# Moving the transposes of the updated residual columns (first three groups of the output and down projections) from TensorE to VectorE block transposes with a DRAM round trip

A Trainium2 kernel in raw Bass, reviewed for correctness before it was run.

## The reference

~~~python
import jax, jax.numpy as jnp
from jax import lax
import numpy as np
D_MODEL = 2048
BATCH = 1
SEQ = 256
DEPTH = 1
CHUNK = 64
D_PLE = 256
FOX_HEAD_DIM = 64
FOX_WIDTH = D_MODEL // 2
FOX_HEADS = FOX_WIDTH // FOX_HEAD_DIM
Q_BLOCK = 128
SSD_HEAD_DIM = 64
SSD_WIDTH = D_MODEL // 2
SSD_HEADS = SSD_WIDTH // SSD_HEAD_DIM
SSD_GROUPS = 2
SSD_STATE = 128
SSD_CONV = 4
SSD_CONV_DIM = SSD_WIDTH + 2 * SSD_GROUPS * SSD_STATE
MIX_WIDTH = FOX_WIDTH + SSD_WIDTH
IN_SPLITS = [
    FOX_WIDTH,
    FOX_WIDTH,
    FOX_WIDTH,
    FOX_HEADS,
    SSD_WIDTH,
    SSD_GROUPS * SSD_STATE,
    SSD_GROUPS * SSD_STATE,
    SSD_WIDTH,
    SSD_HEADS,
]
IN_COLS = int(sum(IN_SPLITS))
D_FF = 5632
FFN_CONV = 3
EPS = 1e-6
kernel_name = "hybrid_fox_ssd_convffn_ple"
def rmsnorm(u, w):
    uf = u.astype(jnp.float32)
    y = uf * lax.rsqrt(jnp.mean(uf * uf, axis=-1, keepdims=True) + EPS)
    return (y * w.astype(jnp.float32)).astype(u.dtype)
def causal_dwconv(u, w, b):
    K = w.shape[0]
    S = u.shape[1]
    up = jnp.pad(u, ((0, 0), (K - 1, 0), (0, 0)))
    return sum(up[:, k:k + S] * w[k] for k in range(K)) + b
def fox_attention(q, k, v, f_logit, b_f):
    Bsz, S, _ = q.shape
    H, Dh = FOX_HEADS, FOX_HEAD_DIM
    scale = Dh ** -0.5
    qh = q.reshape(Bsz, S, H, Dh).transpose(0, 2, 1, 3).astype(jnp.float32)
    kh = k.reshape(Bsz, S, H, Dh).transpose(0, 2, 1, 3).astype(jnp.float32)
    vh = v.reshape(Bsz, S, H, Dh).transpose(0, 2, 1, 3).astype(jnp.float32)
    log_f = jax.nn.log_sigmoid(f_logit.astype(jnp.float32) + b_f.astype(jnp.float32))
    c = jnp.cumsum(log_f, axis=1).transpose(0, 2, 1)
    n_blk = S // Q_BLOCK
    q_blk = qh.reshape(Bsz, H, n_blk, Q_BLOCK, Dh).transpose(2, 0, 1, 3, 4)
    c_blk = c.reshape(Bsz, H, n_blk, Q_BLOCK).transpose(2, 0, 1, 3)
    k_pos = jnp.arange(S)
    def one_block(args):
        qb, cb, i = args
        s = jnp.einsum('bhqd,bhkd->bhqk', qb, kh) * scale
        s = s + cb[..., :, None] - c[..., None, :]
        q_pos = i * Q_BLOCK + jnp.arange(Q_BLOCK)
        mask = k_pos[None, :] <= q_pos[:, None]
        s = jnp.where(mask[None, None], s, -jnp.inf)
        pr = jax.nn.softmax(s, axis=-1)
        return jnp.einsum('bhqk,bhkd->bhqd', pr, vh)
    out = lax.map(one_block, (q_blk, c_blk, jnp.arange(n_blk)))
    out = out.transpose(1, 0, 3, 2, 4).reshape(Bsz, S, H * Dh)
    return out.astype(q.dtype)
def ssd_mixer(xs, Bm, Cm, z, dt_raw, conv_w, conv_b, dt_bias, A_log, D_skip, norm_w):
    Bsz, S, _ = xs.shape
    H, P, G, N, L = SSD_HEADS, SSD_HEAD_DIM, SSD_GROUPS, SSD_STATE, CHUNK
    nc = S // L
    xbc = jnp.concatenate([xs, Bm, Cm], axis=-1)
    xbc = jax.nn.silu(causal_dwconv(xbc, conv_w, conv_b))
    xs, Bm, Cm = jnp.split(xbc, [SSD_WIDTH, SSD_WIDTH + G * N], axis=-1)
    xc = xs.astype(jnp.float32).reshape(Bsz, nc, L, H, P)
    Bc = Bm.astype(jnp.float32).reshape(Bsz, nc, L, G, N)
    Cc = Cm.astype(jnp.float32).reshape(Bsz, nc, L, G, N)
    dt = jax.nn.softplus(dt_raw.astype(jnp.float32) + dt_bias.astype(jnp.float32))
    A = -jnp.exp(A_log.astype(jnp.float32))
    dtc = dt.reshape(Bsz, nc, L, H)
    a_cum = jnp.cumsum(dtc * A, axis=2)
    rep = H // G
    Bh = jnp.repeat(Bc, rep, axis=3)
    Ch = jnp.repeat(Cc, rep, axis=3)
    causal = jnp.tril(jnp.ones((L, L), dtype=bool))
    seg = a_cum[:, :, :, None, :] - a_cum[:, :, None, :, :]
    decay = jnp.exp(jnp.where(causal[None, None, :, :, None], seg, -jnp.inf))
    CB = jnp.einsum('bclgn,bcsgn->bcgls', Cc, Bc)
    CB = jnp.repeat(CB, rep, axis=2)
    y_diag = jnp.einsum('bchls,bclsh,bcsh,bcshp->bclhp', CB, decay, dtc, xc)
    decay_to_end = jnp.exp(a_cum[:, :, -1:, :] - a_cum)
    states = jnp.einsum('bcshn,bcsh,bcsh,bcshp->bchpn', Bh, decay_to_end, dtc, xc)
    chunk_decay = jnp.exp(a_cum[:, :, -1, :])
    def step(h, inp):
        st, dec = inp
        return h * dec[..., None, None] + st, h
    h0 = jnp.zeros((Bsz, H, P, N), jnp.float32)
    _, h_prev = lax.scan(step, h0, (states.transpose(1, 0, 2, 3, 4), chunk_decay.transpose(1, 0, 2)))
    h_prev = h_prev.transpose(1, 0, 2, 3, 4)
    y_off = jnp.einsum('bclhn,bchpn,bclh->bclhp', Ch, h_prev, jnp.exp(a_cum))
    y = y_diag + y_off + D_skip.astype(jnp.float32)[:, None] * xc
    y = y.reshape(Bsz, S, H * P)
    y = y * jax.nn.silu(z.astype(jnp.float32))
    return rmsnorm(y, norm_w).astype(xs.dtype)
def setup_inputs(seed: int = 0) -> dict:
    key = jax.random.key(seed)
    ks = jax.random.split(key, 24)
    f32 = jnp.float32
    def nrm(k, shape, scale):
        return jax.random.normal(k, shape, f32) * scale
    def gain(k, shape):
        return 1.0 + 0.05 * jax.random.normal(k, shape, f32)
    dt0 = jnp.exp(jax.random.uniform(ks[8], (DEPTH, SSD_HEADS), f32,
                                     np.log(1e-3).astype(np.float32), np.log(1e-1).astype(np.float32)))
    dt_bias = dt0 + jnp.log(-jnp.expm1(-dt0))
    return {
        "x": jax.random.normal(ks[0], (BATCH, SEQ, D_MODEL), f32),
        "p": jax.random.normal(ks[1], (DEPTH, BATCH, SEQ, D_PLE), f32),
        "mix_norm_w": gain(ks[2], (DEPTH, D_MODEL)),
        "w_in": nrm(ks[3], (DEPTH, D_MODEL, IN_COLS), D_MODEL ** -0.5),
        "fox_forget_bias": jax.random.uniform(ks[4], (DEPTH, FOX_HEADS), f32, 1.0, 4.0),
        "ssd_conv_w": nrm(ks[5], (DEPTH, SSD_CONV, SSD_CONV_DIM), SSD_CONV ** -0.5),
        "ssd_conv_b": nrm(ks[6], (DEPTH, SSD_CONV_DIM), 0.02),
        "ssd_dt_bias": dt_bias,
        "ssd_A_log": jnp.log(jax.random.uniform(ks[7], (DEPTH, SSD_HEADS), f32, 1.0, 16.0)),
        "ssd_D": gain(ks[9], (DEPTH, SSD_HEADS)),
        "ssd_norm_w": gain(ks[10], (DEPTH, SSD_WIDTH)),
        "w_out": nrm(ks[11], (DEPTH, MIX_WIDTH, D_MODEL), MIX_WIDTH ** -0.5),
        "ffn_norm_w": gain(ks[12], (DEPTH, D_MODEL)),
        "w_gate_up": nrm(ks[13], (DEPTH, D_MODEL, 2 * D_FF), D_MODEL ** -0.5),
        "ffn_conv_w": nrm(ks[14], (DEPTH, FFN_CONV, D_FF), FFN_CONV ** -0.5),
        "ffn_conv_b": nrm(ks[15], (DEPTH, D_FF), 0.02),
        "w_down": nrm(ks[16], (DEPTH, D_FF, D_MODEL), D_FF ** -0.5),
        "ple_norm_w": gain(ks[17], (DEPTH, D_MODEL)),
        "w_ple_gate": nrm(ks[18], (DEPTH, D_MODEL, D_MODEL), D_MODEL ** -0.5),
        "w_ple_proj": nrm(ks[19], (DEPTH, D_PLE, D_MODEL), D_PLE ** -0.5),
        "final_norm_w": gain(ks[20], (D_MODEL,)),
    }
def reference(x, p, mix_norm_w, w_in, fox_forget_bias, ssd_conv_w, ssd_conv_b, ssd_dt_bias,
              ssd_A_log, ssd_D, ssd_norm_w, w_out, ffn_norm_w, w_gate_up, ffn_conv_w,
              ffn_conv_b, w_down, ple_norm_w, w_ple_gate, w_ple_proj, final_norm_w):
    split_idx = [int(v) for v in np.cumsum(IN_SPLITS)[:-1]]
    for i in range(DEPTH):
        h = rmsnorm(x, mix_norm_w[i])
        u = h @ w_in[i]
        q, k, v, f_logit, xs, Bm, Cm, z, dt_raw = jnp.split(u, split_idx, axis=-1)
        y_fox = fox_attention(q, k, v, f_logit, fox_forget_bias[i])
        y_ssd = ssd_mixer(xs, Bm, Cm, z, dt_raw, ssd_conv_w[i], ssd_conv_b[i], ssd_dt_bias[i],
                          ssd_A_log[i], ssd_D[i], ssd_norm_w[i])
        x = x + jnp.concatenate([y_fox, y_ssd], axis=-1) @ w_out[i]
        h = rmsnorm(x, ffn_norm_w[i])
        g, up = jnp.split(h @ w_gate_up[i], [D_FF], axis=-1)
        g = causal_dwconv(g, ffn_conv_w[i], ffn_conv_b[i])
        x = x + (jax.nn.silu(g) * up) @ w_down[i]
        h = rmsnorm(x, ple_norm_w[i])
        gate = jax.nn.sigmoid(h @ w_ple_gate[i])
        x = x + gate * (p[i] @ w_ple_proj[i])
    return rmsnorm(x, final_norm_w)
_drawn_inputs = setup_inputs
def setup_inputs(seed=0):
    import zlib
    import numpy as np
    out = dict(_drawn_inputs(seed))
    spreads = {}
    factors = {'ssd_conv_b': 3.428, 'ffn_conv_b': 6.964, 'ple_norm_w': 8.0}
    for name, (base, spread) in spreads.items():
        noise = np.random.default_rng([zlib.crc32(name.encode()), seed]).standard_normal(out[name].shape)
        drawn = base * np.exp(spread * noise) if base else spread * noise
        out[name] = __import__('jax').numpy.asarray(drawn.astype(out[name].dtype))
    for name, factor in factors.items():
        out[name] = (out[name] * factor).astype(out[name].dtype)
    return out
~~~

## The kernel before

This version passed the check below.

Parts that the change does not touch are left out, as marked.

~~~python
from contextlib import ExitStack
import concourse.bass as bass
from concourse import mybir
F32 = mybir.dt.float32
F32R = mybir.dt.float32r
BF16 = mybir.dt.bfloat16
ALU = mybir.AluOpType
ACT = mybir.ActivationFunctionType
AX_X = mybir.AxisListType.X
P = 128
EPS = 1e-6
MASKED = -1e30
RING = 4
CHUNK = 1024
COLS = 512
MT = COLS // P
HALF = COLS // 2
CONV_STEPS = 7
GATE_STEPS = 8
Z_STEPS = 3
def build(nc, x, p, mix_norm_w, w_in, fox_forget_bias, ssd_conv_w, ssd_conv_b, ssd_dt_bias, ssd_A_log,
          ssd_D, ssd_norm_w, w_out, ffn_norm_w, w_gate_up, ffn_conv_w, ffn_conv_b, w_down, ple_norm_w,
          w_ple_gate, w_ple_proj, final_norm_w, out):
    _, T, D = x.shape
    TT = T // P
    KD = D // P
    DP = p.shape[3]
    H = fox_forget_bias.shape[1]
    W = ssd_norm_w.shape[1]
    HD = W // H
    WT = W // P
    CW = ssd_conv_w.shape[2]
    GN = (CW - W) // 2
    G = GN // P
    CT = CW // P
    F = ffn_conv_w.shape[2]
    FT = F // P
    KC = ssd_conv_w.shape[1]
    KF = ffn_conv_w.shape[1]
    assert T == 256 and TT == 2 and DP == 2 * P and HD == 64 and KC == 4 and KF == 3 and G == 2
    NU = F // (2 * P)
    KU = KD // 2
# ... lines 43 to 55 left out
    SET_A, SET_B, SET_C, SET_D = (2, 3), (4, 5), (0, 1), (6, 7)
    KP = KD // 2
# ... lines 58 to 69 left out
    OUT_SETS, DOWN_SETS = (SET_B, SET_A, SET_C, SET_D), (SET_C, SET_A, SET_B, SET_D)
# ... lines 71 to 76 left out
    KDN = FT // 2
    NDN = D // COLS
    n_ple = n_down + NDN * KDN
    PROJ_AT = 6
    GATE_BANKS, PROJ_BANKS = (SET_C, SET_A), SET_B
# ... lines 82 to 88 left out
    X_PIECES = [(0, 1), (1, 2)] + [(a, a + 2) for a in range(2, KD // 2, 2)]
# ... lines 90 to 93 left out
    with ctx:
        def sb(name, shape, dt=F32):
            return ctx.enter_context(nc.sbuf_tensor(name, shape, dt))
        def sem(name):
            return ctx.enter_context(nc.semaphore(name))
# ... lines 99 to 127 left out
        ROWS_AHEAD = 4
# ... lines 129 to 150 left out
        ssd_rows_dram = nc.dram_tensor("ssd_rows_dram", [H, 3 * P], F32)
        fox_rows_dram = nc.dram_tensor("fox_rows_dram", [H, T], F32)
        ssd_spread = at("ssd_spread", [P, ROWS_AHEAD, 3 * P], offset=79 * K1)
        sel_f = at("sel_f", [P, 2 * H])
        mask, causal = at("mask", [P, 3 * P]), at("causal", [P, 3 * P], offset=30 * K1 + 512)
        dt_tok = at("dt_tok", [P, TT, 2 * H])
        cum_tok = at("cum_tok", [P, TT, 2 * H])
        d_all, d_pairs = at("d_all", [P, H]), at("d_pairs", [P, WT])
        neg_max = at("neg_max", [P, H, TT])
        row_sum = at("row_sum", [P, H, TT])
        row_inv = at("row_inv", [P, H, TT])
        y_sum = at("y_sum", [P, T])
        y_rms = y_sum
        x_squares = at("x_squares", [P, D], offset=0)
        ptok = at("ptok", [P, TT, DP], offset=56 * K1)
        par_rows = at("par_rows", [P, 3, P], offset=58 * K1)
        mix_rows = at("mix_rows", [KD, P], offset=60 * K1)
        scan_keep, cum = at("scan_keep", [2 * H, T], offset=64 * K1), at("cum", [2 * H, T], offset=65 * K1)
        fd_raw = at("fd_raw", [4 * H, T], offset=66 * K1)
        fdt = at("fdt", [P, 6, TT, 2 * H], offset=70 * K1)
        bias_tok, a_tok = (at(n, [P, 2 * H], offset=70 * K1 + (12 + i) * 8 * H) for i, n in enumerate(("bias_tok", "a_tok")))
        idle_in = at("idle_in", [P, COLS], BF16, offset=72 * K1)
        mixHi, mixLo = at("mixHi", [P, KD, T], F32R, 0), at("mixLo", [P, KD, T], F32R, 16 * K1)
# ... lines 174 to 190 left out
        ps = ctx.enter_context(nc.psum_tensor("ps", [P, 8, 512], F32))
# ... lines 192 to 203 left out
        gain_landed, gain_turned, gain_copied = sem("gain_landed"), sem("gain_turned"), sem("gain_copied")
        par_landed, p_landed = sem("par_landed"), sem("p_landed")
        tables_loaded, idle_in_made = sem("tables_loaded"), sem("idle_in_made")
        x_landed = [sem(f"x_landed{j}") for j in range(len(X_PIECES))]
        fd_landed, small_landed, alog_landed = sem("fd_landed"), sem("small_landed"), sem("alog_landed")
        pool_step, consts_made, masks_made = sem("pool_step"), sem("consts_made"), sem("masks_made")
        par_turned, par_copied, p_turned, p_hi_made, p_lo_made = map(
            sem, ("par_turned", "par_copied", "p_turned", "p_hi_made", "p_lo_made"))
        x_turned, x_new = sem("x_turned"), sem("x_new")
        h_hi_made, h_lo_made = sem("h_hi_made"), sem("h_lo_made")
        x_squared, x_summed, root_made, rms_col_made, rms_spread, rms_made = map(
            sem, ("x_squared", "x_summed", "root_made", "rms_col_made", "rms_spread", "rms_made"))
        rms_placed = sem("rms_placed")
        dve_evac = sem("dve_evac")
        part_made, part_added, qk_scaled, qk_landed, conv_first = map(
            sem, ("part_made", "part_added", "qk_scaled", "qk_landed", "conv_first"))
        conv_step, silu_made = sem("conv_step"), sem("silu_made")
        xs_turned, xdt_made, xdt_hi_made, xdt_lo_made = map(sem, ("xs_turned", "xdt_made", "xdt_hi_made", "xdt_lo_made"))
        cb_ready, cb_copied = sem("cb_ready"), sem("cb_copied")
# ... lines 223 to 247 left out
        block = ctx.enter_context(nc.Block())
        def load_chunk(sp, n, src, q=0):
            if n >= RING:
                sp.wait_ge(w_lo_made, n + RING * q - RING + 1)
# ... lines 252 to 277 left out
        def chunk_of(g, c):
            k = CHUNK // g.cols
            return g.view[:, k * c:k * c + k, g.col:g.col + g.cols]
        def multiply_by_pass(pe, n, tiles, bank_of, hi_made, lo_made, turn=None):
            def one_pass(parts_, part):
                for i, k, m, start, stop in tiles:
# ... lines 284 to 289 left out
            pe.wait_ge(*hi_made)
            pe.wait_ge(h_hi_made, top_k + 1)
            one_pass(w_hi, 0)
            pe.wait_ge(h_lo_made, top_k + 1)
            one_pass(w_hi, 1)
            if turn is not None:
# ... lines 296 to 298 left out
        def multiply_wide(pe, n, both_of, bank_of, first, last, q=0):
            pe.wait_ge(w_lo_made, n + RING * q + 1)
            tiles = CHUNK // P
            for i in range(tiles):
# ... lines 303 to 307 left out
                mm = pe.matmul(ps[:, bank_of[m], :], hi, both.rearrange("p b t -> p (b t)"),
                               start=False, stop=last and k == tiles // len(bank_of) - 1, skip_group_check=True)
            return mm.then_inc(w_used, 1)
        def pair_tiles(first, last):
            return [(kk, m, first and kk == 0, last and kk == 1) for kk in range(2) for m in range(MT)]
        WIDE_BANKS = ((0, 1, 2, 3), (4, 5, 6, 7))
        def turned_x(norm, k):
            if norm == 0:
                bank, turn = X_BANKS[(k // 2) % len(X_BANKS)], k // 2
            else:
                bank = (OUT_SETS, DOWN_SETS)[norm - 1][k // MT][k % MT // 2]
                turn = KD // 2 + NDN * (norm - 1) + k // MT
            return ps[:, bank, k % 2 * T:(k % 2 + 1) * T], turn + 1
        def multiply_group(pe, n, g, c, only=(0, 1)):
            opHi, opLo = {"h": (hHi, hLo), "mix": (mixHi, mixLo), "p": (pHi, pLo)}[g.operand]
            first, last = c == 0, c == g.chunks - 1
            if g.wide:
                return multiply_wide(pe, n, lambda k: h_parts[:, 4 * c + k, :, :], g.banks, first, last)
            pe.wait_ge(w_lo_made, n + 1)
            order = [(kk, t) for t in range(TT) for kk in range(2)] if last else [(kk, t) for kk in range(2) for t in range(TT)]
            for i, (kk, t) in enumerate(order):
                if t not in only:
                    continue
# ... lines 331 to 334 left out
                pe.matmul(dst, a, lo, start=False, stop=False)
                mm = pe.matmul(dst, b, hi, start=False, stop=last and kk == 1)
                if g.name[:2] == "pg" and last and i == 1:
                    mm.then_inc(gate_first, 1)
            if n < n_last or (last and only == (1,)):
                mm.then_inc(w_used, 1)
        evacuated = {"q0": (dve_evac, 1)} | {n: (part_added, i + 1) for i, n in enumerate(wide_names)}
        evacuated |= {f"v{i}": (v_lo_made, TT * (i + 1)) for i in range(2)}
        NORM = KD // 2
        evacuated |= {f"o{i}": (h_lo_made, KD + MT * (i + 1)) for i in range(NDN)}
        evacuated |= {f"dn{i}": (h_lo_made, 2 * KD + MT * (i + 1)) for i in range(NDN)}
        part_freed = {n: (conv_step, CONV_STEPS * i + 1) for i, n in enumerate(n for n in wide_names if n[0] in "bx")}
        qk_names = [n for n in wide_names if n[0] in "qk"]
        part_freed |= {n: (qk_landed, 32 * (i + 1)) for i, n in enumerate(qk_names)}
        part_freed |= {n: (z_scaled, i + 1) for i, n in enumerate(n for n in wide_names if n[0] == "z")}
        def part_of(g):
            i = wide_names.index(g.name)
            return conv_out[:, i % 2, :, :] if g.name[0] == "z" else (sumsq, sq)[i % 2][:, :, :]
        def conv_channel(u):
            return WT + 2 * u if u < 2 else 2 * (u - 2)
# ... lines 355 to 357 left out
            for b in banks:
                if b in bank_user:
                    s, val = bank_user[b]
                    waits[s.name] = (s, max(val, waits.get(s.name, (s, 0))[1]))
                bank_user[b] = evacuated[name]
            for s, val in waits.values():
                pe.wait_ge(s, val)
        LEAD = 3
        TURN_AFTER = 2
        end = {g.name: done[g.name] for g in in_groups + out_groups}
        end |= {n[:-1]: done[n] for n in wide_names if n[-1] == "b"}
        pe_after, act_after, dve_after = {}, {}, {}
        def after(table, n, what, *args):
            table.setdefault(n, []).append((what, args))
        def plan():
            def all_after(n, name, *args):
                after(pe_after, n, name, *args)
                after(act_after, n + LEAD, name, *args)
                after(dve_after, n + LEAD, name, *args)
            all_after(end["q0"] + 1, "stats0")
            for g in in_groups:
# ... lines 379 to 426 left out
            for b in range(WT // 2):
                n = end["z1"] + 7 + b + LEAD
                after(dve_after, n, "scale_ssd", b)
                after(act_after, n + 1, "split_ssd", b)
                after(dve_after, n + 2, "split_ssd", b)
            for g in ("o0", "o1", "o2"):
                i = int(g[1])
                after(act_after, end[g] + LEAD, "leave_out", i)
                after(dve_after, end[g] + LEAD, "leave_out", i)
                all_after(end[g] + TURN_AFTER, "turn_out", i)
        plan()
        SQUARE_X_AT = (4, 6)
        SPREAD1_AT = 4
        U_IN, U_TAPS, U_SILU, U_ACT, U_HI, U_LO = LEAD, LEAD + 1, LEAD + 2, LEAD + 3, LEAD + 4, LEAD + 4
        assert U_LO < KU
        GROUP = KP + 1
        SIG_AT, MUL_AT, ADD_AT, SQUARE_AT, GAIN_AT = (GROUP - 1 + LEAD + j for j in (0, 1, 4, 5, 6))
        def run(table, n, steps):
            for name, args in table.get(n, ()):
                if name in steps:
                    steps[name](*args)
        def flush(table, n, steps):
            for m in sorted(k for k in table if k >= n):
                run(table, m, steps)
        S_BANKS = (0, 1, 7)
        TURN_BANK, SPARE_BANK = 6, 7
        X_BANKS = (0, 1, 6, 7)
        XS_BANKS = (0, 1, 6, 7)
# ... lines 455 to 457 left out
        def _(sp):
            as_rows = lambda a: a.rearrange("(r p) -> r p", p=P)
            x_v = x[0].rearrange("(t p) n -> p t n", p=P)
            for j, (a, b) in enumerate(X_PIECES):
                cols = slice(2 * a * P, 2 * b * P)
                sp.dma_start(xtok[:, :, cols], x_v[:, :, cols]).then_inc(x_landed[j], 16)
                if j == 0:
                    sp.dma_start(w_raw[:, 0, 0:COLS], win_v[:, 0, front[0][0].col:front[0][0].col + COLS]).then_inc(first_landed, 16)
# ... lines 466 to 481 left out
                param_rows(0, row, src, n)
                row += n
            load_chunk(sp, RING + 3, chunk_of(*front[RING + 3]))
            for i in range(KC):
                param_rows(1, i * CT, ssd_conv_w[0, i], CT)
            load_chunk(sp, RING + 4, chunk_of(*front[RING + 4]))
            param_rows(1, KC * CT, ffn_conv_w[0, 0], FT)
            param_rows(2, 0, ffn_conv_w[0, 1], FT)
            param_rows(2, FT, ffn_conv_w[0, 2], FT)
            for n in range(RING + 5, len(front)):
                load_chunk(sp, n, chunk_of(*front[n]))
            gu = wgu_v.rearrange("p k (a n) -> p k a n", a=2)
            for j in range(2):
                for k in range(KU):
                    load_unit_chunk(sp, n_ffn + j * KU + k, gu[:, 2 * k:2 * k + 2, :, j * 2 * P:(j + 1) * 2 * P])
            with sp.Fori(0, NU // 2 - 1) as i:
                for j in range(2):
                    for k in range(KU):
                        load_unit_chunk(sp, n_ffn + (2 + j) * KU + k,
                                        gu[:, 2 * k:2 * k + 2, :, bass.ds(i * (4 * P) + (2 + j) * 2 * P, 2 * P)],
                                        i * (2 * KU // RING))
            for g in range(NDN):
                n0 = n_down + g * KDN
                cols = slice(g * COLS, (g + 1) * COLS)
                for c in range(2):
                    load_chunk(sp, n0 + c, wdn_v[:, 2 * c:2 * c + 2, cols])
                with sp.Fori(0, KDN // RING) as q:
                    for j in range(RING):
                        load_chunk(sp, n0 + 2 + j, wdn_v[:, bass.ds(q * (2 * RING) + 2 * (2 + j), 2), cols], q)
            for i, (g, c) in enumerate(tail):
                load_chunk(sp, n_ple + i, chunk_of(g, c))
                if i == RING:
                    sp.dma_start(gain_fin[:, :], final_norm_w.rearrange("(a n) -> a n", a=1).to_broadcast([P, D])).then_inc(gain_fin_landed, 16)
            out_v = out[0].rearrange("(t p) n -> p t n", p=P)
            for t in range(TT):
                for i in range(NDN // 2):
                    for finished, j in ((out_final, NDN // 2 + i), (out_final_act, i)):
                        sp.wait_ge(finished, t * (NDN // 2) + i + 1)
                        cols = slice(j * COLS, (j + 1) * COLS)
                        sp.dma_start(out_v[:, t, cols], xtok[:, t, cols]).then_inc(stored, 16)
            sp.wait_ge(stored, 16 * TT * NDN)
        @block.gpsimd
        def _(pool):
# ... lines 525 to 528 left out
            def linked():
                pool.wait_ge(pool_step, steps[0])
            def select(dst, src, keep, fill, base, per_partition, per_column, n):
                return pool.affine_select(out=dst, in_=src, compare_op=keep, fill=fill, base=base,
# ... lines 533 to 576 left out
            FERRIED_BEFORE = {ROWS_AHEAD: ("k0a", "k0b"), 7: ("q1a",), 10: ("q1b",), 13: ("k1a",), H: ("k1b",)}
# ... lines 578 to 609 left out
        def _(pe):
# ... lines 611 to 720 left out
            STATE_ORDER = ((probT_hi, 2 * HD, 1), (probT_lo, HD, 1), (probT_lo, HD, 0), (probT_hi, 2 * HD, 0))
            VALUE_ORDER = ((probT_hi, 2 * HD, 0), (probT_hi, 2 * HD, 1), (probT_lo, HD, 1), (probT_lo, HD, 0))
            def fox(i):
# ... lines 724 to 743 left out
                if i < H:
# ... lines 745 to 759 left out
                    pe.matmul(ps[:, bank, P:3 * P], queries[:, at_, P:T], keys[:, k, :],
                              start=False, stop=True, skip_group_check=True).then_inc(s_ready, 1)
            def ssd(i):
                if i >= 2:
                    h = i - 2
# ... lines 765 to 773 left out
                    mm.then_inc(yo_ready, 1)
            def turn_xs(half):
                pe.wait_ge(silu_made, 4 + 2 * half)
                if half == 0:
# ... lines 778 to 782 left out
                for t in range(TT):
                    for j in range(WT // 2):
                        mm = pe.transpose(ps[:, XS_BANKS[TT * half + t], j * P:(j + 1) * P],
                                          xsT[:, WT // 2 * half + j, t * P:(t + 1) * P], ident[:, :])
                    mm.then_inc(xs_turned, 1)
            def gate_norm():
                pe.wait_ge(y_squared, 1)
                pe.wait_ge(y_made, H)
                pe.matmul(ps[:, SPARE_BANK, 0:T], ones[:, :], sumsq[:, 0, :], start=True, stop=True).then_inc(y_sums_made, 1)
            steps = dict(turn_par=turn_par, stats0=stats0, fd=fd, turn_fd=turn_fd, turn_falls=turn_falls, cums=cums, cb=cb, fox=fox,
                         ssd=ssd, turn_xs=turn_xs, gate_norm=gate_norm, turn_out=turn_out)
            for n, (g, c) in enumerate(front):
                if c == 0:
                    wait_banks(pe, g.name, g.banks)
                    if g.name == "o2":
                        pe.wait_ge(y_made, H)
                    if g.name == "o3":
                        pe.wait_ge(mix_lo_made, WT)
                if g.name == "bca" and c == 0:
                    pe.wait_ge(gain_copied, 1)
# ... lines 803 to 812 left out
            for j in range(2):
                for k in range(KU):
                    if j == 0:
                        if k == 0:
                            for name in ("o1", "o2"):
                                pe.wait_ge(*evacuated[name])
                        pe.wait_ge(h_lo_made, KD + 2 * k + 2)
                    elif k == 0:
                        pe.wait_ge(rms_made, 2)
                        pe.wait_ge(*evacuated["o3"])
                    ffn_chunk(n_ffn + j * KU + k, k, j)
                    if j == 0 and k == TURN_AFTER - 1:
                        turn_out(NDN - 1)
                    if j == 0 and k == SPREAD1_AT:
                        pe.wait_ge(*evacuated["o0"])
                        spread_placed(1, OUT_SETS[0][0])
            with pe.Fori(0, NU // 2 - 1) as i:
# ... lines 830 to 834 left out
            for g in range(NDN):
                n0 = n_down + g * KDN
                def chunk(j):
# ... lines 838 to 841 left out
                    for kk, t in order:
# ... lines 843 to 847 left out
                        mm = pe.matmul(dst, b, hi, start=False, stop=last and kk == 1)
                    return mm.then_inc(w_used, 1)
                if g < 3:
                    pe.wait_ge(ffn_out, NU + g // 2)
                pe.wait_ge(ffn_lo, NU - 2 if g == 0 else NU)
                for j in range(KDN):
                    if g == 0 and j == KDN - RING:
                        pe.wait_ge(ffn_lo, NU)
                    chunk(j)
                    if g > 0 and j == TURN_AFTER - 1:
                        turn_down(g - 1)
            for n, (g, c) in enumerate(tail):
                i = n // GROUP
                if g.name[:2] == "pg" and c == 0:
                    if i < 2:
                        pe.wait_ge(*evacuated[f"dn{i}"])
                    else:
                        pe.wait_ge(ple_sig, TT * (i - 1))
                if g.name[:2] == "pp":
                    if i == 0:
                        pe.wait_ge(*evacuated["dn2"])
                    else:
                        pe.wait_ge(ple_mul, TT * i)
                if g.name == "pg0":
                    pe.wait_ge(h_lo_made, 2 * KD + 2 * c + 2)
                multiply_group(pe, n_ple + n, g, c, (0, 1) if i < NDN - 1 or g.name[:2] == "pp" else (0,))
                if n == TURN_AFTER - 1:
                    turn_down(NDN - 1)
            for n, (g, c) in enumerate(tail):
                if n >= len(tail) - GROUP and g.name[:2] == "pg":
                    multiply_group(pe, n_ple + n, g, c, (1,))
        @block.scalar
        def _(act):
            def copy(dst, src, scale=1.0):
                return act.activation(dst, src, ACT.Copy, scale=scale)
            def make_h(norm, k, gain):
                source, turn = turned_x(norm, k)
                act.wait_ge(x_turned, turn)
                copy(hHi[:, k, :], source, gain[:, k:k + 1]).then_inc(h_hi_made, 1)
            def square_columns(norm, i):
                for t in range(TT):
                    done_ = TT + NDN * TT * (norm - 1) + TT * i + t
                    act.wait_ge(x_new, NDN * TT * (norm - 1) + TT * i + t + 1)
                    act.wait_ge(x_squared, done_)
                    act.activation(sq[:, :, :], xtok[:, t, i * COLS:(i + 1) * COLS], ACT.Square,
                                   accum_out=x_ssq[:, norm - 1, t, i:i + 1]).then_inc(x_squared, 1)
            def root_x(norm):
                if norm == 0:
                    act.wait_ge(x_squared, TT)
                    act.wait_ge(tables_loaded, 1)
                else:
                    act.wait_ge(x_summed, norm)
                act.activation(root[:, T:T + TT], x_sum[:, norm, :], ACT.Sqrt, bias=eps[:, :], scale=1.0 / D).then_inc(root_made, 1)
            def conv_silu(u):
                act.wait_ge(conv_step, CONV_STEPS * (u + 1))
# ... lines 903 to 915 left out
            def take_part(g):
                i = wide_names.index(g.name)
                act.wait_ge(w_used, done[g.name] + 1)
                if i >= 2:
                    act.wait_ge(*part_freed[wide_names[i - 2]])
                copy(part_of(g)[:, :, :], ps[:, g.banks[0]:g.banks[0] + 2, T:2 * T]).then_inc(part_made, 1)
            def conv_first_tap(u):
                act.wait_ge(conv_step, CONV_STEPS * u + 1)
# ... lines 924 to 1043 left out
            def ffn_unit_part(u, half, unit_end):
                act.wait_ge(w_used, unit_end)
                act.wait_ge(ffn_out, u + 1)
                for part, a in ((sumsq, 0), (sq, 2)):
                    b = WIDE_BANKS[half][a]
                    copy(part[:, :, :], ps[:, b:b + 2, T:2 * T]).then_inc(ffn_part, 1)
            def ffn_unit_silu(u):
                act.wait_ge(ffn_step, u * GATE_STEPS + GATE_STEPS)
                act.activation(silu_g[:, :, :], gate_out[:, :, :], ACT.Silu).then_inc(ffn_silu, 1)
            def ffn_unit_hi(u):
                act.wait_ge(ffn_act, u + 1)
                dst = actHi[:, 2 * u:2 * u + 2, :] if isinstance(u, int) else actHi[:, bass.ds(u * 2, 2), :]
                copy(dst, gate_out[:, :, :]).then_inc(ffn_hi, 1)
            def ffn_steps(k, u, half, unit_end):
                if k == U_IN:
# ... lines 1059 to 1074 left out
                    else:
                        ffn_steps(k, 0, 0, n_ffn + KU)
            with act.Fori(0, NU // 2 - 1) as i:
                for j in range(2):
                    for k in range(KU):
                        make_hi(act, n_ffn + (2 + j) * KU + k, i * (2 * KU // RING))
                        ffn_steps(k, i * 2 + (1 + j), 1 - j, i * (2 * KU) + (n_ffn + (2 + j) * KU))
            for g in range(NDN):
                n0 = n_down + g * KDN
                peeled = 10 if g == 0 else 6
                for c in range(peeled):
                    make_hi(act, n0 + c)
                    if g == 0:
                        ffn_steps(c, NU - 1, 1, n_down)
                    elif c == LEAD:
                        leave_down(g - 1)
                    elif c == LEAD + TURN_AFTER:
                        turn_down(g - 1)
                with act.Fori(0, (KDN - peeled) // RING) as q:
                    for j in range(RING):
                        make_hi(act, n0 + peeled + j, q)
            def ple_sigmoid(i, only=(0, 1)):
                for t in only:
                    if t == 0:
                        act.wait_ge(gate_first, i + 1)
                        act.wait_ge(rms_col_made, 3)
# ... lines 1101 to 1126 left out
            for t in range(TT):
# ... lines 1128 to 1135 left out
                for i in range(NDN // 2):
                    piece = xtok[:, t, i * COLS:(i + 1) * COLS]
                    copy(piece, piece, out_rms[:, t:t + 1]).then_inc(out_final_act, 1)
                if t == 0:
                    act.activation(unread[:, :], eps[:, :], ACT.Sigmoid).then_inc(tables_loaded, 1)
        @block.vector
        def _(dve):
            def make_h(norm, k, gain):
                dve.wait_ge(h_hi_made, norm * KD + k // 2 * 2 + 2)
                dve.scalar_tensor_tensor(hLo[:, k, :], turned_x(norm, k)[0], gain[:, k:k + 1], hHi[:, k, :],
                                         ALU.mult, ALU.subtract).then_inc(h_lo_made, 1)
            def add_columns(i, banks):
                for t in range(TT):
                    cols = xtok[:, t, i * COLS:(i + 1) * COLS]
                    dve.tensor_tensor(cols, ps[:, banks[t], :], cols, ALU.add).then_inc(x_new, 1)
            def sum_columns(norm):
                dve.wait_ge(x_squared, TT + NDN * TT * norm)
                dve.reduce_sum(x_sum[:, norm, :], x_ssq[:, norm - 1, :, :], AX_X).then_inc(x_summed, 1)
            def invert_root(norm):
                dve.wait_ge(root_made, norm + 1)
                dve.reciprocal(rms_col[:, :], root[:, T:T + TT]).then_inc(rms_col_made, 1)
            def place_rms(norm):
                dve.wait_ge(rms_col_made, norm + 1)
                for t in range(TT):
                    dve.tensor_scalar(sumsq[:, 0, t * P:(t + 1) * P], ident[:, :], rms_col[:, t:t + 1], None,
                                      ALU.mult).then_inc(rms_placed, 1)
            def copy_rms(norm, bank):
                dve.wait_ge(rms_spread, norm + 1)
                for j in range(2):
                    ins = dve.tensor_copy(rms[:, j, :], ps[:, bank, 0:T])
                ins.then_inc(rms_made, 1)
                dve.wait_ge(rms_made, norm + 1)
            pair = lambda bank: ps[:, bank, :].rearrange("p (a t) -> p a t", a=2)
            def conv_taps(u, a, b):
# ... lines 1170 to 1314 left out
            def ssd(i):
# ... lines 1316 to 1332 left out
                if i >= 2 and i % 2 == 1:
# ... lines 1334 to 1336 left out
                    dve.scalar_tensor_tensor(tile, tile, d_pairs[:, k:k + 1], y_sum[:, :], ALU.mult, ALU.add).then_inc(ys_made, 1)
            def turn_xs(half):
                heads = slice(half * H // 2, (half + 1) * H // 2)
                h0 = H + half * (H // 2)
# ... lines 1341 to 1350 left out
                for t in range(TT):
                    dve.wait_ge(xdt_hi_made, TT * half + t + 1)
                    dve.tensor_tensor(xdt_parts[:, t, heads, HD:2 * HD], by_head(xdt[:, t, cols]), xdt_parts[:, t, heads, 0:HD],
                                      ALU.subtract).then_inc(xdt_lo_made, 1)
            def split_fox(b):
                dve.wait_ge(mix_hi_made, b + 1)
                dve.tensor_tensor(mixLo[:, 2 * b:2 * b + 2, :], y_foxT[:, 2 * b:2 * b + 2, :], mixHi[:, 2 * b:2 * b + 2, :],
                                  ALU.subtract).then_inc(mix_lo_made, 1)
            def gate_mul(b):
                dve.wait_ge(ys_made, WT)
                dve.wait_ge(z_made, b + 1)
                tiles = slice(2 * b, 2 * b + 2)
                dve.tensor_tensor(xsT[:, tiles, :], xsT[:, tiles, :], zT[:, tiles, :], ALU.mult).then_inc(gated, 1)
            def gate_norm():
                dve.wait_ge(y_root_made, 1)
                dve.reciprocal(y_rms[:, :], root[:, 0:T]).then_inc(y_rms_made, 1)
# ... lines 1367 to 1369 left out
                    dve.scalar_tensor_tensor(xsT[:, k, :], xsT[:, k, :], par_ssdn[:, k:k + 1], y_rms[:, :],
                                             ALU.mult, ALU.mult).then_inc(y_normed, 1)
            def split_ssd(b):
                dve.wait_ge(mix_hi_made, WT // 2 + b + 1)
                dve.tensor_tensor(mixLo[:, WT + 2 * b:WT + 2 * b + 2, :], xsT[:, 2 * b:2 * b + 2, :],
                                  mixHi[:, WT + 2 * b:WT + 2 * b + 2, :], ALU.subtract).then_inc(mix_lo_made, 1)
            def leave_out(i):
                dve.wait_ge(w_used, done[f"o{i}"] + 1)
                add_columns(i, OUT_SETS[i])
            def turn_out(i):
                for k in range(MT * i, MT * (i + 1)):
                    make_h(1, k, par_ffn)
            def leave_down(g):
                dve.wait_ge(w_used, n_down + (g + 1) * KDN)
                add_columns(g, DOWN_SETS[g])
            def turn_down(g):
                for k in range(MT * g, MT * (g + 1)):
                    make_h(2, k, par_ple)
            def turn_par():
                dve.wait_ge(par_turned, 1)
                for i, r in enumerate(par_spans):
                    ins = dve.tensor_copy(par[:, i, 0:r], ps[:, 1, i * P:i * P + r])
                ins.then_inc(par_copied, 1)
            steps = dict(leave_q0=leave_q0, take_part=take_part, turn_par=turn_par, stats0=stats0, fd=fd, logits=logits, softplus=softplus,
                         cumulate=cumulate, make_row=make_row,
# ... lines 1395 to 1399 left out
            dve.wait_ge(gain_turned, 1)
            dve.tensor_copy(par_mix[:, :], ps[:, 4, 0:KD]).then_inc(gain_copied, 1)
            dve.wait_ge(gain_copied, 1)
            for n in range(len(front)):
# ... lines 1404 to 1406 left out
                if n == 0:
                    dve.wait_ge(first_hi_made, 1)
                    dve.tensor_tensor(w_lo[:, 0, 0:COLS], w_raw[:, 0, 0:COLS], w_hi[:, 0, 0:COLS], ALU.subtract).then_inc(first_lo_made, 1)
                    dve.wait_ge(w_hi_made, 1)
                    dve.tensor_tensor(w_lo[:, 0, COLS:CHUNK], w_raw[:, 0, COLS:CHUNK], w_hi[:, 0, COLS:CHUNK],
                                      ALU.subtract).then_inc(w_lo_made, 1)
                else:
                    make_lo(dve, n)
                if n == NORM:
                    invert_root(0)
                    dve.wait_ge(wfd_hi_made, 1)
                    dve.tensor_tensor(w_fd_parts[:, :, 2 * H:4 * H], w_fd[:, :, :], w_fd_parts[:, :, 0:2 * H],
                                      ALU.subtract).then_inc(wfd_lo_made, 1)
                run(dve_after, n, steps)
            def ffn_unit_conv(u, half, b):
# ... lines 1422 to 1455 left out
            def ffn_unit_lo(u):
                dve.wait_ge(ffn_hi, u + 1)
                sl = slice(2 * u, 2 * u + 2) if isinstance(u, int) else bass.ds(u * 2, 2)
                dve.tensor_tensor(actLo[:, sl, :], gate_out[:, :, :], actHi[:, sl, :], ALU.subtract).then_inc(ffn_lo, 1)
            def ffn_steps(k, u, half, unit_end):
                if k == U_IN:
# ... lines 1462 to 1485 left out
                    else:
                        ffn_steps(k, 0, 0, n_ffn + KU)
            with dve.Fori(0, NU // 2 - 1) as i:
                for j in range(2):
                    for k in range(KU):
                        make_lo(dve, n_ffn + (2 + j) * KU + k, i * (2 * KU // RING))
                        ffn_steps(k, i * 2 + (1 + j), 1 - j, i * (2 * KU) + (n_ffn + (2 + j) * KU))
            for g in range(NDN):
                n0 = n_down + g * KDN
                peeled = 10 if g == 0 else 6
                for c in range(peeled):
                    make_lo(dve, n0 + c)
                    if g == 0:
                        ffn_steps(c, NU - 1, 1, n_down)
                    elif c == LEAD:
                        leave_down(g - 1)
                    elif c == LEAD + TURN_AFTER:
                        turn_down(g - 1)
                with dve.Fori(0, (KDN - peeled) // RING) as q:
                    for j in range(RING):
                        make_lo(dve, n0 + peeled + j, q)
            def gate_projection(i, t):
                dve.wait_ge(ple_sig, TT * i + t + 1)
                if i > 0:
                    dve.wait_ge(out_added, TT * (i - 1) + t + 1)
                dve.tensor_tensor(gate_x[:, t, :], ps[:, PROJ_BANKS[t], :], pg_sig[:, t, :], ALU.mult).then_inc(ple_mul, 1)
            def ple_add(i, t):
                dve.wait_ge(ple_mul, TT * i + t + 1)
                cols = xtok[:, t, i * COLS:(i + 1) * COLS]
                dve.tensor_tensor(cols, cols, gate_x[:, t, :], ALU.add).then_inc(out_added, 1)
            def ple_gain(i, t):
                dve.wait_ge(out_squared, TT * i + t + 1)
                if i + t == 0:
                    dve.wait_ge(gain_fin_landed, 16)
                cols = xtok[:, t, i * COLS:(i + 1) * COLS]
                dve.tensor_tensor(cols, cols, gain_fin[:, i * COLS:(i + 1) * COLS], ALU.mult).then_inc(out_gained, 1)
            for n in range(len(tail)):
                make_lo(dve, n_ple + n)
# ... lines 1524 to 1552 left out
_INS = ["x", "p", "mix_norm_w", "w_in", "fox_forget_bias", "ssd_conv_w", "ssd_conv_b", "ssd_dt_bias", "ssd_A_log",
        "ssd_D", "ssd_norm_w", "w_out", "ffn_norm_w", "w_gate_up", "ffn_conv_w", "ffn_conv_b", "w_down",
        "ple_norm_w", "w_ple_gate", "w_ple_proj", "final_norm_w"]
def kernel(**inputs):
# ... lines 1557 to 1561 left out
    for name in _INS:
        a = np.ascontiguousarray(inputs[name])
        arrays[f"in_{name}"] = a
        args.append(nc.dram_tensor(f"in_{name}", a.shape, mybir.dt.from_np(a.dtype), kind="ExternalInput").ap())
    out = nc.dram_tensor("out_x", arrays["in_x"].shape, F32, kind="ExternalOutput").ap()
# ... lines 1567 to 1570 left out
~~~

## The change

The kernel needs x transposed after the output projection and again after the down projection. For column groups 0 to 2 of each, VectorE now transposes 32x32 blocks of the new columns into `turn_blocks`. The sync engine sends them to `turn_dram` and reads them back with the blocks put in place in `turned_cols`, and `make_h` reads that tile instead of PSUM. This frees TensorE and the PSUM banks earlier, while the last group keeps its TensorE transpose because nothing is left to hide the trip behind.

~~~diff
--- before.py
+++ after.py
@@ -160,8 +160,15 @@
         row_sum = at("row_sum", [P, H, TT])
         row_inv = at("row_inv", [P, H, TT])
         y_sum = at("y_sum", [P, T])
         y_rms = y_sum
+        BLK = 32
+        NB = P // BLK
+        turn_blocks, turned_cols = [], []
+        for place in (40 * K1, 8 * FT * T):
+            turn_blocks.append(at(f"turn_blocks{len(turn_blocks)}", [P, TT, COLS], offset=place))
+            turned_cols.append(at(f"turned_cols{len(turned_cols)}", [P, TT * NB, MT, BLK], offset=place + 4 * K1))
+        turn_dram = nc.dram_tensor("turn_dram", [TT, P, COLS], F32)
         x_squares = at("x_squares", [P, D], offset=0)
         ptok = at("ptok", [P, TT, DP], offset=56 * K1)
         par_rows = at("par_rows", [P, 3, P], offset=58 * K1)
         mix_rows = at("mix_rows", [KD, P], offset=60 * K1)
@@ -209,8 +216,9 @@
         pool_step, consts_made, masks_made = sem("pool_step"), sem("consts_made"), sem("masks_made")
         par_turned, par_copied, p_turned, p_hi_made, p_lo_made = map(
             sem, ("par_turned", "par_copied", "p_turned", "p_hi_made", "p_lo_made"))
         x_turned, x_new = sem("x_turned"), sem("x_new")
+        blocks_made, blocks_out, cols_landed = sem("blocks_made"), sem("blocks_out"), sem("cols_landed")
         h_hi_made, h_lo_made = sem("h_hi_made"), sem("h_lo_made")
         x_squared, x_summed, root_made, rms_col_made, rms_spread, rms_made = map(
             sem, ("x_squared", "x_summed", "root_made", "rms_col_made", "rms_spread", "rms_made"))
         rms_placed = sem("rms_placed")
@@ -315,10 +323,33 @@
             if norm == 0:
                 bank, turn = X_BANKS[(k // 2) % len(X_BANKS)], k // 2
             else:
                 bank = (OUT_SETS, DOWN_SETS)[norm - 1][k // MT][k % MT // 2]
-                turn = KD // 2 + NDN * (norm - 1) + k // MT
+                turn = KD // 2 + norm - 1
             return ps[:, bank, k % 2 * T:(k % 2 + 1) * T], turn + 1
+        def carried(norm, i):
+            return norm > 0 and i < NDN - 1
+        def carried_before(norm, i):
+            return (NDN - 1) * (norm - 1) + i
+        def carried_x(norm, k):
+            return turned_cols[norm - 1][:, :, k % MT, :], 64 * (carried_before(norm, k // MT) + 1)
+        by_block = lambda tile: tile.rearrange("p (a q) -> p a q", q=BLK)
+        def carry_out(sp, norm, i):
+            n = carried_before(norm, i)
+            sp.wait_ge(blocks_made, TT * (n + 1))
+            if n > 0:
+                sp.wait_ge(cols_landed, 64 * n)
+            sp.dma_start(turn_dram.rearrange("t p c -> p t c"), turn_blocks[norm - 1][:, :, :]).then_inc(blocks_out, 16)
+        def carry_back(sp, norm, i):
+            n = carried_before(norm, i)
+            sp.wait_ge(blocks_out, 16 * (n + 1))
+            if i > 0:
+                sp.wait_ge(h_lo_made, norm * KD + MT * i)
+            by_quarter = turn_dram.rearrange("t (i k) (j c) -> j k (t i) c", k=BLK, j=NB)
+            for j in range(NB):
+                rows_ = slice(j * BLK, (j + 1) * BLK)
+                sp.dma_start(turned_cols[norm - 1][rows_, :, :, :].rearrange("p a m q -> p a (m q)"),
+                             by_quarter[j]).then_inc(cols_landed, 16)
         def multiply_group(pe, n, g, c, only=(0, 1)):
             opHi, opLo = {"h": (hHi, hLo), "mix": (mixHi, mixLo), "p": (pHi, pLo)}[g.operand]
             first, last = c == 0, c == g.chunks - 1
             if g.wide:
@@ -340,10 +371,11 @@
                 mm.then_inc(w_used, 1)
         evacuated = {"q0": (dve_evac, 1)} | {n: (part_added, i + 1) for i, n in enumerate(wide_names)}
         evacuated |= {f"v{i}": (v_lo_made, TT * (i + 1)) for i in range(2)}
         NORM = KD // 2
-        evacuated |= {f"o{i}": (h_lo_made, KD + MT * (i + 1)) for i in range(NDN)}
-        evacuated |= {f"dn{i}": (h_lo_made, 2 * KD + MT * (i + 1)) for i in range(NDN)}
+        evacuated |= {f"o{i}": (x_new, TT * (i + 1)) for i in range(NDN - 1)}
+        evacuated |= {f"dn{i}": (x_new, TT * (NDN + i + 1)) for i in range(NDN - 1)}
+        evacuated |= {"o3": (h_lo_made, 2 * KD), "dn3": (h_lo_made, 3 * KD)}
         part_freed = {n: (conv_step, CONV_STEPS * i + 1) for i, n in enumerate(n for n in wide_names if n[0] in "bx")}
         qk_names = [n for n in wide_names if n[0] in "qk"]
         part_freed |= {n: (qk_landed, 32 * (i + 1)) for i, n in enumerate(qk_names)}
         part_freed |= {n: (z_scaled, i + 1) for i, n in enumerate(n for n in wide_names if n[0] == "z")}
@@ -363,11 +395,12 @@
             for s, val in waits.values():
                 pe.wait_ge(s, val)
         LEAD = 3
         TURN_AFTER = 2
+        CARRY_OUT, CARRY_BACK, H_AFTER = LEAD + 5, LEAD + 7, LEAD + 7
         end = {g.name: done[g.name] for g in in_groups + out_groups}
         end |= {n[:-1]: done[n] for n in wide_names if n[-1] == "b"}
-        pe_after, act_after, dve_after = {}, {}, {}
+        pe_after, act_after, dve_after, sp_before = {}, {}, {}, {}
         def after(table, n, what, *args):
             table.setdefault(n, []).append((what, args))
         def plan():
             def all_after(n, name, *args):
@@ -432,9 +465,12 @@
             for g in ("o0", "o1", "o2"):
                 i = int(g[1])
                 after(act_after, end[g] + LEAD, "leave_out", i)
                 after(dve_after, end[g] + LEAD, "leave_out", i)
-                all_after(end[g] + TURN_AFTER, "turn_out", i)
+                after(sp_before, end[g] + CARRY_OUT, "carry_out", i)
+                after(sp_before, end[g] + CARRY_BACK, "carry_back", i)
+                after(act_after, end[g] + H_AFTER, "turn_out", i)
+                after(dve_after, end[g] + H_AFTER, "turn_out", i)
         plan()
         SQUARE_X_AT = (4, 6)
         SPREAD1_AT = 4
         U_IN, U_TAPS, U_SILU, U_ACT, U_HI, U_LO = LEAD, LEAD + 1, LEAD + 2, LEAD + 3, LEAD + 4, LEAD + 4
@@ -487,13 +523,16 @@
             load_chunk(sp, RING + 4, chunk_of(*front[RING + 4]))
             param_rows(1, KC * CT, ffn_conv_w[0, 0], FT)
             param_rows(2, 0, ffn_conv_w[0, 1], FT)
             param_rows(2, FT, ffn_conv_w[0, 2], FT)
+            steps = dict(carry_out=lambda i: carry_out(sp, 1, i), carry_back=lambda i: carry_back(sp, 1, i))
             for n in range(RING + 5, len(front)):
+                run(sp_before, n, steps)
                 load_chunk(sp, n, chunk_of(*front[n]))
             gu = wgu_v.rearrange("p k (a n) -> p k a n", a=2)
             for j in range(2):
                 for k in range(KU):
+                    run(sp_before, n_ffn + j * KU + k, steps)
                     load_unit_chunk(sp, n_ffn + j * KU + k, gu[:, 2 * k:2 * k + 2, :, j * 2 * P:(j + 1) * 2 * P])
             with sp.Fori(0, NU // 2 - 1) as i:
                 for j in range(2):
                     for k in range(KU):
@@ -502,13 +541,18 @@
                                         i * (2 * KU // RING))
             for g in range(NDN):
                 n0 = n_down + g * KDN
                 cols = slice(g * COLS, (g + 1) * COLS)
-                for c in range(2):
+                peeled = 2 if g == 0 else 14
+                for c in range(peeled):
+                    if c == CARRY_OUT:
+                        carry_out(sp, 2, g - 1)
+                    if c == CARRY_BACK:
+                        carry_back(sp, 2, g - 1)
                     load_chunk(sp, n0 + c, wdn_v[:, 2 * c:2 * c + 2, cols])
-                with sp.Fori(0, KDN // RING) as q:
+                with sp.Fori(0, (KDN - peeled) // RING) as q:
                     for j in range(RING):
-                        load_chunk(sp, n0 + 2 + j, wdn_v[:, bass.ds(q * (2 * RING) + 2 * (2 + j), 2), cols], q)
+                        load_chunk(sp, n0 + peeled + j, wdn_v[:, bass.ds(q * (2 * RING) + 2 * (peeled + j), 2), cols], q)
             for i, (g, c) in enumerate(tail):
                 load_chunk(sp, n_ple + i, chunk_of(g, c))
                 if i == RING:
                     sp.dma_start(gain_fin[:, :], final_norm_w.rearrange("(a n) -> a n", a=1).to_broadcast([P, D])).then_inc(gain_fin_landed, 16)
@@ -789,9 +833,9 @@
                 pe.wait_ge(y_squared, 1)
                 pe.wait_ge(y_made, H)
                 pe.matmul(ps[:, SPARE_BANK, 0:T], ones[:, :], sumsq[:, 0, :], start=True, stop=True).then_inc(y_sums_made, 1)
             steps = dict(turn_par=turn_par, stats0=stats0, fd=fd, turn_fd=turn_fd, turn_falls=turn_falls, cums=cums, cb=cb, fox=fox,
-                         ssd=ssd, turn_xs=turn_xs, gate_norm=gate_norm, turn_out=turn_out)
+                         ssd=ssd, turn_xs=turn_xs, gate_norm=gate_norm)
             for n, (g, c) in enumerate(front):
                 if c == 0:
                     wait_banks(pe, g.name, g.banks)
                     if g.name == "o2":
@@ -853,10 +897,8 @@
                 for j in range(KDN):
                     if g == 0 and j == KDN - RING:
                         pe.wait_ge(ffn_lo, NU)
                     chunk(j)
-                    if g > 0 and j == TURN_AFTER - 1:
-                        turn_down(g - 1)
             for n, (g, c) in enumerate(tail):
                 i = n // GROUP
                 if g.name[:2] == "pg" and c == 0:
                     if i < 2:
@@ -880,8 +922,13 @@
         def _(act):
             def copy(dst, src, scale=1.0):
                 return act.activation(dst, src, ACT.Copy, scale=scale)
             def make_h(norm, k, gain):
+                if carried(norm, k // MT):
+                    source, landings = carried_x(norm, k)
+                    act.wait_ge(cols_landed, landings)
+                    copy(by_block(hHi[:, k, :]), source, gain[:, k:k + 1]).then_inc(h_hi_made, 1)
+                    return
                 source, turn = turned_x(norm, k)
                 act.wait_ge(x_turned, turn)
                 copy(hHi[:, k, :], source, gain[:, k:k + 1]).then_inc(h_hi_made, 1)
             def square_columns(norm, i):
@@ -1080,16 +1127,16 @@
                         make_hi(act, n_ffn + (2 + j) * KU + k, i * (2 * KU // RING))
                         ffn_steps(k, i * 2 + (1 + j), 1 - j, i * (2 * KU) + (n_ffn + (2 + j) * KU))
             for g in range(NDN):
                 n0 = n_down + g * KDN
-                peeled = 10 if g == 0 else 6
+                peeled = 10 if g == 0 else 14
                 for c in range(peeled):
                     make_hi(act, n0 + c)
                     if g == 0:
                         ffn_steps(c, NU - 1, 1, n_down)
                     elif c == LEAD:
                         leave_down(g - 1)
-                    elif c == LEAD + TURN_AFTER:
+                    elif c == H_AFTER:
                         turn_down(g - 1)
                 with act.Fori(0, (KDN - peeled) // RING) as q:
                     for j in range(RING):
                         make_hi(act, n0 + peeled + j, q)
@@ -1141,14 +1188,27 @@
         @block.vector
         def _(dve):
             def make_h(norm, k, gain):
                 dve.wait_ge(h_hi_made, norm * KD + k // 2 * 2 + 2)
+                if carried(norm, k // MT):
+                    dve.scalar_tensor_tensor(by_block(hLo[:, k, :]), carried_x(norm, k)[0], gain[:, k:k + 1], by_block(hHi[:, k, :]),
+                                             ALU.mult, ALU.subtract).then_inc(h_lo_made, 1)
+                    return
                 dve.scalar_tensor_tensor(hLo[:, k, :], turned_x(norm, k)[0], gain[:, k:k + 1], hHi[:, k, :],
                                          ALU.mult, ALU.subtract).then_inc(h_lo_made, 1)
             def add_columns(i, banks):
                 for t in range(TT):
                     cols = xtok[:, t, i * COLS:(i + 1) * COLS]
                     dve.tensor_tensor(cols, ps[:, banks[t], :], cols, ALU.add).then_inc(x_new, 1)
+            def turn_blocks_of(norm, i):
+                n = carried_before(norm, i)
+                if n > 0:
+                    dve.wait_ge(blocks_out, 16 * n)
+                for t in range(TT):
+                    dve.wait_ge(x_new, NDN * TT * (norm - 1) + TT * i + t + 1)
+                    dve.transpose(turn_blocks[norm - 1][:, t, :].rearrange("p (j m q) -> p m j q", j=NB, q=BLK),
+                                  xtok[:, t, i * COLS:(i + 1) * COLS].rearrange("p (m j k) -> p m j k", j=NB, k=BLK)
+                                  ).then_inc(blocks_made, 1)
             def sum_columns(norm):
                 dve.wait_ge(x_squared, TT + NDN * TT * norm)
                 dve.reduce_sum(x_sum[:, norm, :], x_ssq[:, norm - 1, :, :], AX_X).then_inc(x_summed, 1)
             def invert_root(norm):
@@ -1375,14 +1435,18 @@
                                   mixHi[:, WT + 2 * b:WT + 2 * b + 2, :], ALU.subtract).then_inc(mix_lo_made, 1)
             def leave_out(i):
                 dve.wait_ge(w_used, done[f"o{i}"] + 1)
                 add_columns(i, OUT_SETS[i])
+                if carried(1, i):
+                    turn_blocks_of(1, i)
             def turn_out(i):
                 for k in range(MT * i, MT * (i + 1)):
                     make_h(1, k, par_ffn)
             def leave_down(g):
                 dve.wait_ge(w_used, n_down + (g + 1) * KDN)
                 add_columns(g, DOWN_SETS[g])
+                if carried(2, g):
+                    turn_blocks_of(2, g)
             def turn_down(g):
                 for k in range(MT * g, MT * (g + 1)):
                     make_h(2, k, par_ple)
             def turn_par():
@@ -1491,16 +1555,16 @@
                         make_lo(dve, n_ffn + (2 + j) * KU + k, i * (2 * KU // RING))
                         ffn_steps(k, i * 2 + (1 + j), 1 - j, i * (2 * KU) + (n_ffn + (2 + j) * KU))
             for g in range(NDN):
                 n0 = n_down + g * KDN
-                peeled = 10 if g == 0 else 6
+                peeled = 10 if g == 0 else 14
                 for c in range(peeled):
                     make_lo(dve, n0 + c)
                     if g == 0:
                         ffn_steps(c, NU - 1, 1, n_down)
                     elif c == LEAD:
                         leave_down(g - 1)
-                    elif c == LEAD + TURN_AFTER:
+                    elif c == H_AFTER:
                         turn_down(g - 1)
                 with dve.Fori(0, (KDN - peeled) // RING) as q:
                     for j in range(RING):
                         make_lo(dve, n0 + peeled + j, q)
~~~

## The check

The check is the build for the chip, then a run in the instruction-level simulator with its race detector on. The run must end, and the outputs must be finite and agree with the reference within bounds. The ways it can end:

A. it passes
B. a data race: two accesses to the same memory (SBUF, PSUM or DRAM) that nothing orders, a PSUM bank conflict among them
C. a semaphore race: a wait that different increments can meet, or an increment or clear that is not ordered with a wait and can change what the wait sees
D. deadlock or hang: instructions wait on each other for ever, whether the build finds the cycle, the simulator stops, or the run times out
E. NaN or inf turns up in an output or on the way
F. wrong values: finite, but they differ from the reference by more than the check allows
G. a read of memory that was never written or still holds another tile's data, or an access out of bounds
H. the build refuses the kernel: no space, an operand or instruction that the hardware rules do not allow, or a check of the builder such as low-precision accumulation
I. the chip stops the program with an error

## The review, before the run

**Layout.** The VectorE transpose puts `xtok[32i+q, t, 128m+32j+k]` at `turn_blocks[32i+k, t, 128j+32m+q]`. `by_quarter[j]` reads `turn_dram[t, 32i+k, 128j+c]` as [32, 8, 128] and lands it on partitions 32j+k. So `turned_cols[32j+k, 4t+i, m, q]` is column 32j+k of tile m for token 128t+32i+q. That matches `by_block(hHi[:, k, :])` and `k % MT`. The `(t i)` merge is legal: the t stride is 65536 and four i strides of 16384 make the same. The skill's VectorE page gives 32x32 blocks only, which is what the code assumes. All tiles on the trip are F32, and the F32R rounding stays in `copy`.

**`turn_blocks`.** VectorE writes it after its own `x_new` wait. The DMA reads it after `blocks_made >= 2(n+1)`. The rewrite waits for `blocks_out >= 16n`. Safe.

**`turn_dram`.** Reads wait for `blocks_out >= 16(n+1)`. The next write waits for `cols_landed >= 64n`, which is all four DMAs of the trip before. Safe across both norms, since n runs 0 to 5.

**`turned_cols`.** ScalarE waits for `64(n+1)`, a full total, so no partial mix of DMAs meets it. VectorE is covered through `h_hi_made`. The next landing waits for `h_lo_made >= norm*KD + MT*i`, which implies both readers are done.

**Arena reuse.** 40–48 KiB is clear of `mixHi`/`mixLo` (0–32 KiB). If the activations start at 0, as 8*FT*T suggests, it overlaps `actHi` and `actLo` tiles 20–23. Those are written after `turn_out(2)` has read, with ordering through `cols_landed` and `h_hi_made`. The second place, 88–96 KiB, starts where `actLo` would end. What else lives there is in lines not shown.

**PSUM.** Banks of o0–o2 and dn0–dn2 are now read only by `add_columns`, so `x_new` counts 2, 4, 6 and 10, 12, 14 are the right release. o3 and dn3 keep `h_lo_made` 32 and 48. `x_turned` now grows by one per norm: 8, then 9, then 10, matching `KD // 2 + norm - 1` plus one.

**Reuse of h.** For the carried groups, ScalarE no longer waits on TensorE through `x_turned`. The chain `w_used`, `x_new`, `blocks_made`, DMA, `cols_landed` still puts every earlier read of h first.

**Down-projection loops.** KDN is 22. Peeling 14 leaves 8, so two trips of four; peeling 2 leaves 20, so five. Weight indices end at 44. SP carries out before chunk 8, after VectorE's work at chunk 3, and back before chunk 10. ScalarE and VectorE use the result after chunk 10. A load waits only for a chunk four earlier, so no cycle forms.

**Least trusted: the tail of the output phase.** `turn_out(2)` is now at `end["o2"] + 10`. Each out group has 8 chunks. If all of o3 follows o2, `n_ffn` is `end["o2"] + 9`, so this step lands at `n_ffn + 1`, outside the `range(len(front))` loops. The diff gives SP a `run(sp_before, n_ffn + ...)`. ScalarE and VectorE must already run or flush their tables past the front; `flush` exists but its call is not shown. If they do not, `h_lo_made` stops short and TensorE waits for ever.

With a flush just before the FFN loop, SP needs only `w_lo_made >= n_ffn - 3` to reach the carry back, so it proceeds. With a run inside the loop, `n_ffn + 1` precedes the likely place of `turn_out(3)`, near `n_ffn + 4`, so the h counts stay in order.

If the o groups were interleaved by halves, only four chunks would follow o2. The step would then fall at `n_ffn + 5`. A flush would stick, because SP would need `w_lo_made >= n_ffn + 1` first. Choosing 10 and extending SP's loop suggest the first order and a table that continues.

**Build.** The 4-D access patterns on `dve.transpose` and three more semaphores look acceptable. Numerics are unchanged, since a transpose moves values exactly.

Chances: A 0.55, B 0.08, C 0.02, D 0.19, E 0.01, F 0.05, G 0.03, H 0.06, I 0.01.

Forecast: A

## The result

The version passed the check. It also gave the right result on a Trainium2 chip.

## Which parts matter

Each of these was run through the same check:

- the change without its part at lines 857 to 1084 (from `if g > 0 and j == TURN_AFTER - 1:`) of the kernel before: deadlocked ("DeadlockException: Deadlock detected! / simulate(): machine quiescent with 51 timeline(s) still parked — deadlock: /   core 0 I-3591: parked on DeviceAcquire { device: Engine { engine: PE, component: WAIT_STAGE }, role: OTHER, parts: DeviceParts { mask: 65535, mode: 0 } }")

## Why

**The source of h and its counts.** For groups 0 to 2, ScalarE waits on `act.wait_ge(cols_landed, landings)` with `64 * (carried_before(norm, k // MT) + 1)`, and VectorE follows through `h_hi_made`. TensorE's `x_turned` now counts only the last group: 8 turns for norm 0, then 9 and 10. This matches `turn = KD // 2 + norm - 1` plus one. One increment per turn is inferred from the old formula, since the turn code is left out.

**The leave-out run.** It dropped TensorE's removal of `turn_down(g - 1)`, ScalarE's `carried` branch and ScalarE's `peeled` of 14. The rest of the change stayed, and the run deadlocked. In code order, ScalarE reaches its norm-1 `make_h` for o0 at `end[g] + H_AFTER` and there waits for `x_turned >= 9`. TensorE supplies the ninth turn only in `turn_out(NDN - 1)`, after `front` and after chunk 1 of the FFN.

Before that point TensorE needs `pe.wait_ge(h_lo_made, KD + 2 * k + 2)`, which is 18 at k = 0. VectorE raises that count only after `h_hi_made >= 18`, which ScalarE owes. Each waits for the other. TensorE may already stop earlier for weights that ScalarE no longer splits. The message names an instruction parked on the PE's wait stage, which fits but does not say which semaphore is short.

A second fault would stand behind that one. ScalarE would peel 6 chunks while `elif c == H_AFTER:` asks for chunk 10, so `turn_down` would never run for dn0 to dn2. The run does not separate these pieces. In the full change 14 exceeds 10, and 22 - 14 = 8 still divides by `RING`.

**The round trip.** `turn_dram` is a single buffer. `sp.wait_ge(blocks_out, 16 * (n + 1))` orders the read-back behind the write. `sp.wait_ge(cols_landed, 64 * n)` orders the next write behind the four reads. The same waits keep trips apart, so four DMAs can share `cols_landed`: every wait is for a full total, and the next trip starts only after it. Dropping the first wait would leave the write and the read of the same DRAM bytes unordered (not run). The second order also follows through VectorE if the o groups run one after another: its `make_h` for one trip, which needs `h_hi_made` and so `cols_landed`, comes before the next trip's `blocks_made`.

**Reuse of tiles.** `turn_blocks` is rewritten only after `dve.wait_ge(blocks_out, 16 * n)`. `turned_cols` is refilled only after `sp.wait_ge(h_lo_made, norm * KD + MT * i)`, which implies that both readers are done.

**PSUM banks.** The banks of the carried groups have `add_columns` as last reader, and its own increments of `x_new` (2, 4, 6 and 10, 12, 14) release them. The last groups still need `h_lo_made` at 32 and 48.

**The end of the output phase.** If o3's eight chunks follow o2, `carry_back` for o2 falls at `n_ffn + 1`. The added `run(sp_before, n_ffn + j * KU + k, steps)` issues it there. Without that line it would never be issued and `cols_landed` would stop short (not run). The pass shows that ScalarE and VectorE also perform `turn_out(2)`. The lines that do so are left out.

**Layout.** The block transpose followed by `by_quarter[j]` puts column 32j+k on partition 32j+k, with tokens in the order `by_block` reads. A wrong axis order in `"t (i k) (j c) -> j k (t i) c"` could scramble the transposed x silently (not run).

**Not settled.** What else occupies the memory at 40 and 88 KiB is not printed. The passed check, race detector and comparison together, covers it as a whole for the run made. Nothing shown measures whether the change is faster.

## On a chip

The chip run gave the right result, so it agrees with the simulator for that run, but one run does not cover every DMA timing. The Trainium skill's page on DMA says that DMAs on one engine or queue are not ordered with each other and that only the full completion count shows the data has landed. The code waits for full counts at each step of the DRAM trip, so it does not depend on lucky timing there.

## The review in hindsight

The forecast of A was right. The deciding step was tracing the trip through `turn_dram` with numbers: `blocks_made >= 2(n+1)`, `blocks_out >= 16(n+1)`, `cols_landed` at 64 per trip. Together with the index check of `by_quarter`, that covered the races on the trip and the layout of its result.

The doubt about `turn_out(2)` landing at `n_ffn + 1` was placed well. The review took SP's extended `run` as a sign that the other tables continue, and it gave D a fair 0.19. The pass shows that both engines perform the step, though not whether by a run or a flush.

Nothing in the section on the down loops was wrong, but one condition was left unstated. It checked that 8 divides by `RING` and that chunk 10 is used, but it never said that `peeled` must exceed `H_AFTER` on ScalarE and VectorE. It also checked `x_turned` at 8, 9, 10 without saying that a ScalarE still reading through `turned_x` would hang on 9. Both halves of that coupling are in the printed diff, and the leave-out run, which dropped both of ScalarE's parts and TensorE's removal together, deadlocked.

## What to carry to other kernels

When a producer moves from one engine to another, check that every consumer that waited directly on the old one changes its semaphore with it. Here, leaving out ScalarE's new branch and peel count, together with TensorE's removal, deadlocked the kernel. When a step moves to a later trip, check that the unrolled part of the loop on each engine still reaches that trip, and that the remainder still divides by the ring. When data travels through DRAM and back, make the read wait for the full completion count of the write, because the Trainium skill's DMA page says sharing a queue does not order the two.
